# Two Conformer-style layers: feed-forward, convolution, windowed attention and memory attention

A Trainium2 kernel in Tile, and a series of changes to it. Each change is traced through the code, then its result is given.

The kernel keeps the residual `h` in SBUF with features on partitions and runs two layers, each a feed-forward, a mixer (gated convolution, windowed attention, attention over a memory) and a second feed-forward. Each weight block is loaded by DMA into a "raw" tile and split into a high and a low F32R part, and `mm3` forms a product from three matmuls accumulated in PSUM. ScalarE does the activations and many evacuations, VectorE the elementwise work and reductions, and GpSimd the `pow` and some elementwise work on SBUF tiles. All buffers are tagged tiles: a tag owns a fixed number of slots for the whole kernel, a tile takes a slot at its first write and gives it back after its last accessor. Semaphores follow from the recorded reads and writes, so correctness turns on whether the slots fit the memory and whether every waiting tile can obtain one.

## The inputs

The reference program's inputs, by name, type and shape:

~~~text
x: float32 [1, 512, 1024]
mem: float32 [1, 256, 1024]
positions: int32 [1, 512]
ffn1_norm: float32 [2, 1024]
ffn1_w1: float32 [2, 1024, 2816]
ffn1_w3: float32 [2, 1024, 2816]
ffn1_w2: float32 [2, 2816, 1024]
mix_norm: float32 [2, 1024]
w_in: float32 [2, 1024, 1664]
conv_w: float32 [2, 31, 384]
conv_b: float32 [2, 384]
conv_ln_g: float32 [2, 384]
conv_ln_b: float32 [2, 384]
swa_q_norm: float32 [2, 64]
swa_k_norm: float32 [2, 64]
swa_sinks: float32 [2, 6]
mem_norm: float32 [2, 1024]
w_mem_kv: float32 [2, 1024, 512]
mem_q_norm: float32 [2, 64]
mem_k_norm: float32 [2, 64]
w_out: float32 [2, 1024, 1024]
ffn2_norm: float32 [2, 1024]
ffn2_w1: float32 [2, 1024, 2816]
ffn2_w3: float32 [2, 1024, 2816]
ffn2_w2: float32 [2, 2816, 1024]
final_norm: float32 [2, 1024]
~~~

## The kernel

This version passes the check below.

~~~python
import math
from contextlib import ExitStack, nullcontext
import numpy as np
import concourse.bass as bass
import concourse.tile as tile
from concourse import mybir
from concourse._compat import with_exitstack
F32 = mybir.dt.float32
F32R = mybir.dt.float32r
I32 = mybir.dt.int32
AF = mybir.ActivationFunctionType
ALU = mybir.AluOpType
AX = mybir.AxisListType
ALL = slice(None)
P = 128
D = 1024
S = 512
L = 2
MEM = 256
KD = D // P
NT = S // P
FF = 2816
NF = FF // P
QUARTERS = ((0, 6), (6, 6), (12, 5), (17, 5))
CC = 3
TAPS = 31
PAD = TAPS - 1
CCH = 384
NH = 6
NM = 4
HD = 64
EPS = 1e-6
NEG = -1e30
HEADS = (0, 3, 1, 4, 2, 5)
N_FFN1, N_MIX, N_FFN2, N_FIN, N_MEM = range(5)
UNIT = 1024
NC_SMALL = CC * TAPS + 3 * CC
ROW = 4 * HD + NH
PI2 = 2.0 * math.pi
MAGIC = 12582912.0
POOL_TAPS = 0
FILL = ()
ORDER = "c0 c1 q v c2 w0 r0 w1 r1 w2 r2 w3 r3 t0 t1 t2 s"
def cut(v, bits):
    m, e = math.frexp(v)
    return math.ldexp(math.floor(m * 2**bits), e - bits)
def parts(v):
    a = cut(v, 12)
    b = cut(v - a, 12)
    return a, b, float(np.float32(v - a - b))
@with_exitstack
def trunk(ctx: ExitStack, tc: tile.TileContext, xT, memT, pos, w1a, w3a, w2a, w1b, w3b, w2b,
          wconv, wqk, wvm, wmem, wout, gains, small, rows, consts, out):
    nc = tc.nc
    V, G, A, T = nc.vector, nc.gpsimd, nc.scalar, nc.tensor
    const = ctx.enter_context(tc.tile_pool(name="const", bufs=1))
    res = ctx.enter_context(tc.tile_pool(name="res", bufs=1))
    wst = ctx.enter_context(tc.tile_pool(name="wst", bufs=4))
    gp = ctx.enter_context(tc.tile_pool(name="gp", bufs=8))
    tmp = ctx.enter_context(tc.tile_pool(name="tmp", bufs=4))
    sml = ctx.enter_context(tc.tile_pool(name="sml", bufs=4))
    ps_mm = ctx.enter_context(tc.tile_pool(name="ps_mm", bufs=3, space=bass.MemoryType.PSUM))
    ps_ax = ctx.enter_context(tc.tile_pool(name="ps_ax", bufs=2, space=bass.MemoryType.PSUM))
    turn = [0]
    def mm():
        turn[0] += 1
        return bank([P, S], "mm" if turn[0] % 4 else "cf")
    def bank(shape, tag):
        if tag == "mm":
            return ps_mm.tile(shape, F32, tag=tag, name=tag)
        return ps_ax.tile(shape, F32, tag=tag, name=tag, bufs=1 if tag == "cf" else 2)
    def tm(name, tag="t", bufs=None):
        return tmp.tile([P, S], F32, tag=tag, name=name, **({"bufs": bufs} if bufs else {}))
    def sm(n, name, tag="s", bufs=12):
        return sml.tile([P, 8], F32, tag=tag, name=name, bufs=bufs)[:, 0:n]
    h = res.tile([P, KD, S], F32, name="h")
    for k in range(0, KD, 2):
        A.dma_start(h[:, k : k + 2, :], xT[:, k : k + 2, :])
    gn = const.tile([P, L, 5, KD], F32, name="gn")
    G.dma_start(gn, gains)
    cst = const.tile([P, P + 256 + 32], F32, name="cst")
    G.dma_start(cst, consts)
    ident = cst[:, 0:P]
    mask = cst[:, P : P + 256]
    invf = cst[:, P + 256 : P + 288]
    par = const.tile([P, L, NC_SMALL], F32, name="par")
    G.dma_start(par, small)
    rw = const.tile([P, L, ROW], F32, name="rw")
    G.dma_start(rw, rows)
    posi = const.tile([P, NT], I32, name="posi")
    G.dma_start(posi, pos)
    onesq = const.tile([P, P], F32, name="onesq")
    V.memset(onesq, 1.0)
    nhalf = const.tile([P, 8], F32, name="nhalf")
    V.memset(nhalf, -0.5)
    ypad = const.tile([P, CC, PAD + S], F32, name="ypad")
    G.memset(ypad[:, :, 0:PAD], 0.0)
    onec = onesq[:, 0:1]
    nsink = const.tile([P, L, NH], F32, name="nsink")
    V.tensor_scalar(out=nsink, in0=rw[:, :, 4 * HD : 4 * HD + NH], scalar1=-1.0, scalar2=None, op0=ALU.mult)
    def split(hi, lo, x, on):
        A.activation(hi, x, AF.Copy)
        on.tensor_tensor(out=lo, in0=x, in1=hi.bitcast(F32), op=ALU.subtract)
    def split_scaled(hi, lo, x, col):
        A.activation(hi, x, AF.Copy, scale=col)
        V.scalar_tensor_tensor(out=lo, in0=x, scalar=col, in1=hi.bitcast(F32), op0=ALU.mult, op1=ALU.subtract)
    def raw_tile(src, cols):
        raw = wst.tile([P, UNIT], F32, tag="raw", name="raw", bufs=3)
        nc.sync.dma_start(raw[:, 0:cols], src)
        return raw
    def pair():
        return (wst.tile([P, UNIT], F32R, tag="whi", name="whi"), wst.tile([P, UNIT], F32R, tag="wlo", name="wlo"))
    def weights(src, cols, on):
        raw = raw_tile(src, cols)
        hi, lo = pair()
        split(hi[:, 0:cols], lo[:, 0:cols], raw[:, 0:cols], on)
        return hi, lo
    def mm3(ps, a, b, first, last):
        T.matmul(ps, a[0], b[0], start=first, stop=False)
        T.matmul(ps, a[0], b[1], start=False, stop=False)
        T.matmul(ps, a[1], b[0], start=False, stop=last)
    def at(p, *idx):
        return tuple(x[idx] for x in p)
    def blk(k, n=P):
        return slice(k * n, (k + 1) * n)
    def project(ps, w, x):
        for k in range(KD):
            mm3(ps, at(w, ALL, blk(k)), at(x, ALL, k, ALL), k == 0, k == KD - 1)
    def rsq(v, n):
        r = sm(n, f"rsq{n}")
        G.tensor_tensor(out=r, in0=v, in1=nhalf[:, 0:n], op=ALU.pow)
        return r
    def col_sums(acc, n):
        ss = bank([P, 4], "cf")
        for t in range(n):
            T.matmul(ss[:, t : t + 1], acc[:, blk(t)], onec, start=True, stop=True)
        return ss
    def rms_cols(acc, n, width):
        ss = col_sums(acc, n)
        v = sm(n, f"ms{n}")
        V.tensor_scalar(out=v, in0=ss[:, 0:n], scalar1=1.0 / width, scalar2=EPS, op0=ALU.mult, op1=ALU.add)
        return rsq(v, n)
    def spread(r, tag):
        dg = tm("dg", "sq", 2).rearrange("p (t q) -> p t q", t=NT)
        V.tensor_tensor(out=dg, in0=ident.unsqueeze(1).to_broadcast([P, NT, P]),
                        in1=r.unsqueeze(2).to_broadcast([P, NT, P]), op=ALU.mult)
        pr = bank([P, S], "pt")
        T.matmul(pr, onesq, dg.rearrange("p t q -> p (t q)"), start=True, stop=True)
        R = res.tile([P, S], F32, tag=tag, name=tag)
        A.activation(R, pr, AF.Copy)
        return R
    class Stat:
        def __init__(self, tag, n=S):
            self.acc, self.tag, self.n = None, tag, n
        def add(self, src, scale=1.0):
            if self.acc is None:
                self.acc = res.tile([P, S], F32, tag=self.tag, name=self.tag)[:, 0 : self.n]
                A.activation(self.acc, src, AF.Square, scale=scale)
                return
            sq = tm("sq", "sq", 2)[:, 0 : self.n]
            A.activation(sq, src, AF.Square, scale=scale)
            V.tensor_tensor(out=self.acc, in0=self.acc, in1=sq, op=ALU.add)
    def operand():
        return (res.tile([P, KD, S], F32R, tag="xhi", name="xhi"), res.tile([P, KD, S], F32R, tag="xlo", name="xlo"))
    class Next:
        def __init__(self, gain, *stats):
            self.x, self.gain, self.stats = operand(), gain, stats
        def __call__(self, d):
            split_scaled(self.x[0][:, d, :], self.x[1][:, d, :], h[:, d, :], self.gain[:, d : d + 1])
            for s, scale in self.stats:
                s.add(h[:, d, :], 1.0 if scale is None else scale[:, d : d + 1])
    def ffn(l, w1, w3, w2, x, R, last, aside=None):
        def up(f):
            pp = []
            for w in (w1, w3):
                ps = mm()
                project(ps, weights(w[l, f], 1024, V), x)
                pp.append(ps)
            u, g = tm("u", "pr", 3), tm("g")
            V.tensor_tensor(out=u, in0=pp[0], in1=R, op=ALU.mult)
            A.activation(u, u, AF.Silu)
            V.tensor_tensor(out=g, in0=pp[1], in1=R, op=ALU.mult)
            V.tensor_tensor(out=g, in0=g, in1=u, op=ALU.mult)
            hi, lo = gp.tile([P, S], F32R, tag="ghi", name="ghi"), gp.tile([P, S], F32R, tag="glo", name="glo")
            split(hi, lo, g, V)
            return hi, lo
        g = {}
        for n, (f0, nf) in enumerate(QUARTERS):
            ahead = 1 if n + 1 < len(QUARTERS) else 0
            for f in range(f0, f0 + nf + ahead):
                if f not in g:
                    g[f] = up(f)
            for d in range(KD):
                w = weights(w2[l, d, :, f0 * P : (f0 + nf) * P], nf * P, V)
                ps = mm()
                for j in range(nf):
                    mm3(ps, at(w, ALL, blk(j)), g[f0 + j], j == 0, j == nf - 1)
                V.scalar_tensor_tensor(out=h[:, d, :], in0=ps, scalar=0.5, in1=h[:, d, :], op0=ALU.mult, op1=ALU.add)
                if not ahead:
                    last(d)
            if aside and not n:
                aside()
    cs = const.tile([P, NT, 32], F32, name="cs")
    sn = const.tile([P, NT, 32], F32, name="sn")
    def rope_tables():
        n = [P, NT, 32]
        w1, w2 = tm("rope1"), tm("rope2")
        a, a1, a0, k, r, q, z, ang = (x[:, blk(i)].rearrange("p (t e) -> p t e", t=NT) for x in (w1, w2) for i in range(4))
        def rnd(dst, src, mul):
            V.tensor_scalar(out=dst, in0=src, scalar1=mul, scalar2=MAGIC, op0=ALU.mult, op1=ALU.add)
            V.tensor_scalar(out=dst, in0=dst, scalar1=-MAGIC, scalar2=None, op0=ALU.add)
        def mad(dst, x, c, y):
            V.scalar_tensor_tensor(out=dst, in0=x, scalar=c, in1=y, op0=ALU.mult, op1=ALU.add)
        pf = sm(NT, "pf")
        V.tensor_copy(pf, posi)
        V.tensor_tensor(out=ang, in0=invf.unsqueeze(1).to_broadcast(n), in1=pf.unsqueeze(2).to_broadcast(n), op=ALU.mult)
        C = parts(PI2)
        rnd(a, ang, 1.0 / 4096)
        mad(r, a, -4096.0, ang)
        rnd(a1, a, 1.0 / 1024)
        mad(a0, a1, -1024.0, a)
        rnd(k, r, 1.0 / PI2)
        for c in C:
            mad(r, k, -c, r)
        for x, unit in ((a0, 4096.0), (a1, 4096.0 * 1024.0)):
            Q = parts(math.fmod(unit, PI2))
            rnd(k, x, math.fmod(unit, PI2) / PI2)
            V.tensor_scalar(out=q, in0=x, scalar1=Q[0], scalar2=None, op0=ALU.mult)
            mad(q, k, -C[0], q)
            for i in (1, 2):
                V.tensor_scalar(out=z, in0=x, scalar1=Q[i], scalar2=None, op0=ALU.mult)
                mad(z, k, -C[i], z)
                V.tensor_tensor(out=q, in0=q, in1=z, op=ALU.add)
            V.tensor_tensor(out=r, in0=r, in1=q, op=ALU.add)
        def fold(dst, shift):
            V.tensor_scalar(out=dst, in0=r, scalar1=shift, scalar2=None, op0=ALU.add)
            rnd(k, dst, 1.0 / PI2)
            for c in C:
                mad(dst, k, -c, dst)
            V.tensor_scalar(out=dst, in0=dst, scalar1=3.1415925, scalar2=-3.1415925, op0=ALU.min, op1=ALU.max)
        fold(q, 0.0)
        fold(z, math.pi / 2)
        A.activation(sn, q, AF.Sin)
        A.activation(cs, z, AF.Sin)
    qT = res.tile([P, CC, S], F32, name="qT")
    kz = res.tile([P, 2, S], F32, name="kz")
    qmT = res.tile([P, 2, S], F32, name="qmT")
    vn = res.tile([P, NT, P], F32, name="vn")
    mz = res.tile([P, 2, 2, MEM], F32, name="mz")
    for i in range(2):
        G.memset(kz[blk(1 - i, HD), i, :], 0.0)
        G.memset(mz[blk(1 - i, HD), :, i, :], 0.0)
    mvn = res.tile([P, 2, 256], F32, name="mvn")
    cv = res.tile([P, CC, S], F32, name="cv")
    rmem = const.tile([P, 2], F32, name="rmem")
    def heads(x):
        return x.rearrange("p (h e) -> p h e", e=HD)
    def head_scale(ps, col, n):
        sq = tm("hsq", "sq", 2)[:, 0 : n * HD]
        A.activation(sq, ps, AF.Square, scale=col)
        ss, v = sm(n, f"hs{n}"), sm(n, f"hv{n}")
        V.tensor_reduce(out=ss, in_=heads(sq), axis=AX.X, op=ALU.add)
        V.tensor_scalar(out=v, in0=ss, scalar1=1.0 / HD, scalar2=EPS, op0=ALU.mult, op1=ALU.add)
        return rsq(v, n)
    def per_head(x, r, n):
        V.tensor_tensor(out=heads(x), in0=heads(x), in1=r.unsqueeze(2).to_broadcast([P, n, HD]), op=ALU.mult)
    def row(l, i):
        return rw[:, l, i * HD : (i + 1) * HD]
    cg = res.tile([P, NT, 2, 2, 32], F32, name="cg")
    sg = res.tile([P, NT, 2, 2, 32], F32, name="sg")
    gmem = const.tile([P, HD], F32, name="gmem")
    def tables(l):
        n = [P, NT, 2, 32]
        for i in range(2):
            g = row(l, i).rearrange("p (s e) -> p s e", s=2)
            V.tensor_tensor(out=cg[:, :, i], in0=cs.unsqueeze(2).to_broadcast(n), in1=g.unsqueeze(1).to_broadcast(n), op=ALU.mult)
            for half, sign in ((0, -1.0), (1, 1.0)):
                V.scalar_tensor_tensor(out=sg[:, :, i, half], in0=sn, scalar=sign,
                                       in1=g[:, 1 - half : 2 - half, :].to_broadcast([P, NT, 32]), op0=ALU.mult, op1=ALU.mult)
        V.tensor_tensor(out=gmem, in0=row(l, 2), in1=row(l, 3), op=ALU.mult)
    def to_columns(dst, src, n):
        pt = bank([P, n, P], "pt")
        for c in range(n):
            T.transpose(pt[:, c, :], src[:, blk(c)], ident)
        if dst is not None:
            A.activation(dst, pt[:, 0 : dst.shape[1], :], AF.Copy)
        return pt
    def memory(l):
        st = Stat("st", MEM) if l == 0 else None
        pp = [bank([P, S], "po") for _ in range(2)]
        for i in range(2):
            raw = raw_tile(memT[:, 4 * i : 4 * i + 4, :], 1024)
            m = pair()
            for k in range(4):
                c = blk(k, MEM)
                split_scaled(m[0][:, c], m[1][:, c], raw[:, c], gn[:, l, N_MEM, 4 * i + k : 4 * i + k + 1])
                if st:
                    st.add(raw[:, c])
            for n in range(2):
                w = weights(wmem[l, 2 * i + n], 1024, V)
                for t in range(2):
                    for j in range(2):
                        k = 2 * n + j
                        mm3(pp[t], at(m, ALL, slice(k * MEM + t * P, k * MEM + t * P + P)), at(w, ALL, blk(j, 512)),
                            not i and not k, i == 1 and k == 3)
        if st:
            V.tensor_copy(rmem, rms_cols(st.acc, 2, D))
        for t in range(2):
            A.activation(mvn[:, t, :], pp[t][:, 256:512], AF.Copy, scale=rmem[:, t : t + 1])
            q = tm("mk")[:, 0:256]
            A.activation(q, pp[t][:, 0:256], AF.Copy, scale=rmem[:, t : t + 1])
            r = head_scale(pp[t][:, 0:256], rmem[:, t : t + 1], NM)
            per_head(q, r, NM)
            V.tensor_tensor(out=heads(q), in0=heads(q), in1=gmem.unsqueeze(1).to_broadcast([P, NM, HD]), op=ALU.mult)
            pt = to_columns(None, q, 2)
            for i in range(2):
                e = blk(i, HD)
                A.activation(mz[e, :, i, blk(t)], pt[e], AF.Copy, scale=-(HD**-0.5))
    def prepare(l):
        if l == 0:
            rope_tables()
        tables(l)
        memory(l)
    def mixer(l, x, R, rc, last):
        o = CC * TAPS
        conv_w = par[:, l, 0:o].rearrange("p (c j) -> p c j", c=CC)
        conv_b, ln_g, ln_b = (par[:, l, o + i * CC : o + (i + 1) * CC] for i in range(3))
        sink = rw[:, l, 4 * HD : 4 * HD + NH]
        y = [(gp.tile([P, S], F32R, tag="ghi", name="yhi"), gp.tile([P, S], F32R, tag="glo", name="ylo")) for _ in range(KD)]
        marks = {}
        after = tc.issue_after
        def conv_in(c, hold=None):
            pp = []
            for i in range(2):
                ps = bank([P, S], "cf") if c in FILL else mm()
                with after(marks[hold[i]].ins) if hold else nullcontext():
                    project(ps, weights(wconv[l, c, i], 1024, G), x)
                pp.append(ps)
            u, s = ypad[:, c, PAD:], tm("gate", "cv", 2)
            V.tensor_tensor(out=u, in0=pp[0], in1=R, op=ALU.mult)
            V.tensor_tensor(out=s, in0=pp[1], in1=R, op=ALU.mult)
            A.activation(s, s, AF.Sigmoid)
            V.tensor_tensor(out=u, in0=u, in1=s, op=ALU.mult)
        def queries():
            ww = [weights(wqk[l, i], 1024, G) for i in range(4)]
            for t in range(NT):
                ps = mm()
                for k in range(KD):
                    mm3(ps, at(x, ALL, k, blk(t)), at(ww[k // 2], ALL, blk(k % 2, 512)), k == 0, k == KD - 1)
                q = tm("q")
                A.activation(q, ps, AF.Copy, scale=rc[:, t : t + 1])
                r = head_scale(ps, rc[:, t : t + 1], 8)
                q2 = tm("q2")
                qv, q2v = (z.rearrange("p (h s e) -> p h s e", s=2, e=32) for z in (q, q2))
                for i, (h0, n) in enumerate(((0, NH), (NH, 2))):
                    for half in range(2):
                        G.tensor_tensor(out=q2v[:, h0 : h0 + n, half, :], in0=qv[:, h0 : h0 + n, 1 - half, :],
                                        in1=sg[:, t, i, half].unsqueeze(1).to_broadcast([P, n, 32]), op=ALU.mult)
                for i, (h0, n) in enumerate(((0, NH), (NH, 2))):
                    z = heads(q)[:, h0 : h0 + n, :]
                    V.tensor_tensor(out=z, in0=z, in1=cg[:, t, i].rearrange("p s e -> p (s e)").unsqueeze(1).to_broadcast([P, n, HD]),
                                    op=ALU.mult)
                V.tensor_tensor(out=q, in0=q, in1=q2, op=ALU.add)
                per_head(q, r, 8)
                pt = to_columns(qT[:, :, blk(t)], q, 4)
                for i in range(2):
                    e = blk(i, HD)
                    A.activation(kz[e, i, blk(t)], pt[e, CC, :], AF.Copy, scale=-(HD**-0.5))
        def values():
            ww = [weights(wvm[l, i], 768, G) for i in range(4)]
            for t in range(NT):
                ps = mm()
                for k in range(KD):
                    mm3(ps[:, 0:CCH], at(x, ALL, k, blk(t)), at(ww[k // 2], ALL, blk(k % 2, CCH)), k == 0, k == KD - 1)
                A.activation(vn[:, t, :], ps[:, 256:CCH], AF.Copy, scale=rc[:, t : t + 1])
                q = tm("mq")[:, 0:256]
                A.activation(q, ps[:, 0:256], AF.Copy, scale=rc[:, t : t + 1])
                per_head(q, head_scale(ps[:, 0:256], rc[:, t : t + 1], NM), NM)
                to_columns(qmT[:, :, blk(t)], q, 2)
        def weighted(c, nk, scores, nm, den, values, po):
            pr = tm("pr", "pr", 3).rearrange("p (i k) -> p i k", i=2)
            for i in range(2):
                n = 2 * c + i
                A.activation(pr[:, i, 0 : nk * P], scores[:, i, 0 : nk * P], AF.Exp, bias=nm[:, n : n + 1], scale=-1.0,
                             accum_out=den[:, n : n + 1])
            pt = bank([P, 2, 2, P], "pt")
            for i in range(2):
                for j in range(nk):
                    T.transpose(pt[:, i, j, :], pr[:, i, blk(j)], ident)
            ptb = tm("ptb", "ptb", 2).rearrange("p (i j q) -> p i j q", i=2, j=2)
            A.activation(ptb[:, :, 0:nk, :], pt[:, :, 0:nk, :], AF.Copy)
            for i in range(2):
                for j in range(nk):
                    T.matmul(po[:, 2 * c + i, :], ptb[:, i, j, :], values(j, i), start=(j == 0), stop=(j == nk - 1))
        def attended(b, c0, c1, po, rd):
            n = 2 * (c1 - c0)
            z = tmp.tile([P, (c1 - c0) * P], F32, tag=f"yn{c0}", name="yn", bufs=2)
            V.tensor_tensor(out=heads(z), in0=po, in1=rd.unsqueeze(2).to_broadcast([P, n, HD]), op=ALU.mult)
            pt = bank([P, c1 - c0, P], "cf")
            for c in range(c1 - c0):
                T.transpose(pt[:, c, :], z[:, blk(c)], ident)
            for c in range(c1 - c0):
                hi, lo = at(y[CC + c0 + c], ALL, blk(b))
                split(hi, lo, pt[:, c, :], V)
        def window(b):
            nk = 2 if b else 1
            b0, W = b - nk + 1, nk * P
            nm, es, den, rd = (sm(NH, f"a{n}", "a", 16) for n in range(4))
            po = bank([P, NH, HD], "po")
            for c in range(CC):
                ps = bank([P, 2, 256], "mm")
                m = T.matmul(ps[:, :, 0:W], qT[:, c, blk(b)], kz[:, :, b0 * P : b0 * P + W], start=True, stop=True)
                marks.setdefault(f"w{b}", m)
                for i in range(2):
                    n = 2 * c + i
                    V.tensor_tensor_reduce(out=ps[:, i, 0:W], in0=ps[:, i, 0:W], in1=mask[:, 256 - W : 256], scale=1.0,
                                           scalar=nsink[:, l, n : n + 1], op0=ALU.add, op1=ALU.min, accum_out=nm[:, n : n + 1])
                weighted(c, nk, ps, nm, den, lambda j, i: vn[:, b0 + j, blk(i, HD)], po)
            V.tensor_tensor(out=es, in0=sink, in1=nm, op=ALU.add)
            A.activation(es, es, AF.Exp)
            V.tensor_tensor(out=den, in0=den, in1=es, op=ALU.add)
            V.reciprocal(rd, den)
            attended(b, 0, CC, po, rd)
        def recall(b):
            nm, den, rd = (sm(NM, f"m{n}", "a", 16) for n in range(3))
            po = bank([P, NM, HD], "po")
            for c in range(2):
                ps = bank([P, 2, 256], "mm")
                m = T.matmul(ps, qmT[:, c, blk(b)], mz[:, c], start=True, stop=True)
                marks.setdefault(f"r{b}", m)
                V.tensor_reduce(out=nm[:, 2 * c : 2 * c + 2], in_=ps, axis=AX.X, op=ALU.min)
                weighted(c, 2, ps, nm, den, lambda j, i: mvn[:, j, blk(2 * c + i, HD)], po)
            V.reciprocal(rd, den)
            attended(b, CC, CC + 2, po, rd)
        def taps(c):
            def at_tap(j):
                return ypad[:, c, j : j + S], conv_w[:, c, j : j + 1]
            first = TAPS - POOL_TAPS
            y_, w_ = at_tap(0)
            V.tensor_scalar(out=cv[:, c, :], in0=y_, scalar1=w_, scalar2=conv_b[:, c : c + 1], op0=ALU.mult, op1=ALU.add)
            for j in range(1, first):
                y_, w_ = at_tap(j)
                V.scalar_tensor_tensor(out=cv[:, c, :], in0=y_, scalar=w_, in1=cv[:, c, :], op0=ALU.mult, op1=ALU.add)
            if POOL_TAPS:
                acc = tm("tap", "cv", 2)
                for j in range(first, TAPS):
                    y_, w_ = at_tap(j)
                    z = acc if j == first else tm("tap2", "tap2", 1)
                    G.tensor_scalar(out=z, in0=y_, scalar1=w_, scalar2=None, op0=ALU.mult)
                    if j > first:
                        G.tensor_tensor(out=acc, in0=acc, in1=z, op=ALU.add)
                V.tensor_tensor(out=cv[:, c, :], in0=cv[:, c, :], in1=acc, op=ALU.add)
        def swish():
            s1 = tm("ln1", "cv", 2)
            G.tensor_tensor(out=s1, in0=cv[:, 0, :], in1=cv[:, 1, :], op=ALU.add)
            G.tensor_tensor(out=s1, in0=s1, in1=cv[:, 2, :], op=ALU.add)
            pm = bank([P, S], "pt")
            T.matmul(pm, onesq, s1, start=True, stop=True)
            st = Stat("st")
            for c in range(CC):
                V.scalar_tensor_tensor(out=cv[:, c, :], in0=pm, scalar=-1.0 / CCH, in1=cv[:, c, :], op0=ALU.mult, op1=ALU.add)
                st.add(cv[:, c, :])
            RL = spread(rms_cols(st.acc, NT, CCH), "RL")
            for c in range(CC):
                s = tm("swish", "cv", 2)
                V.tensor_tensor(out=s, in0=cv[:, c, :], in1=RL, op=ALU.mult)
                A.activation(s, s, AF.Silu, scale=ln_g[:, c : c + 1], bias=ln_b[:, c : c + 1])
                split(y[c][0], y[c][1], s, V)
        for step in ORDER.split():
            f = {"c": conv_in, "q": queries, "v": values, "w": window, "r": recall, "t": taps, "s": swish}[step[0]]
            if "@" in step:
                conv_in(int(step[1]), step[3:].split(","))
            else:
                f(*map(int, step[1:]))
        oo = []
        for d in range(KD):
            w = weights(wout[l, d, :, CCH:], 640, G)
            ps = bank([P, S], ("mm", "mm", "mm", "cf", "po", "po", "pt", "pt")[d])
            for n in range(5):
                mm3(ps, at(w, ALL, blk(n)), y[CC + n], n == 0, False)
            oo.append(ps)
        for d in range(KD):
            w = weights(wout[l, d, :, 0:CCH], CCH, G)
            for n in range(CC):
                mm3(oo[d], at(w, ALL, blk(n)), y[n], False, n == CC - 1)
            V.tensor_tensor(out=h[:, d, :], in0=oo[d], in1=h[:, d, :], op=ALU.add)
            last(d)
    st = Stat("st")
    nxt = Next(gn[:, 0, N_FFN1], (st, None))
    for d in range(KD):
        nxt(d)
    R = spread(rms_cols(st.acc, NT, D), "R")
    for l in range(L):
        x, st = nxt.x, Stat("st")
        nxt = None
        def into(gain, *stats):
            def last(d):
                nonlocal nxt
                if d == 0:
                    nxt = Next(gain, *stats)
                nxt(d)
            return last
        ffn(l, w1a, w3a, w2a, x, R, into(gn[:, l, N_MIX], (st, None)), lambda: prepare(l))
        rc = const.tile([P, NT], F32, tag="rc", name="rc")
        V.tensor_copy(rc, rms_cols(st.acc, NT, D))
        R = spread(rc, "R")
        st = Stat("st")
        mixer(l, nxt.x, R, rc, into(gn[:, l, N_FFN2], (st, None)))
        R = spread(rms_cols(st.acc, NT, D), "R")
        st, st2 = Stat("st"), None
        if l + 1 < L:
            st2 = Stat("RL")
            gg = const.tile([P, KD], F32, name="gg")
            V.tensor_tensor(out=gg, in0=gn[:, l, N_FIN, :], in1=gn[:, l + 1, N_FFN1, :], op=ALU.mult)
            last = into(gg, (st, None), (st2, gn[:, l, N_FIN]))
        else:
            def last(d):
                st.add(h[:, d, :])
        ffn(l, w1b, w3b, w2b, nxt.x, R, last)
        rf = rms_cols(st.acc, NT, D)
        if st2:
            ss = col_sums(st2.acc, NT)
            v, r2 = sm(NT, "v2"), sm(NT, "r2")
            V.tensor_tensor(out=v, in0=rf, in1=rf, op=ALU.mult)
            V.tensor_tensor(out=v, in0=ss, in1=v, op=ALU.mult)
            V.tensor_scalar(out=v, in0=v, scalar1=1.0 / D, scalar2=EPS, op0=ALU.mult, op1=ALU.add)
            V.tensor_tensor(out=r2, in0=rsq(v, NT), in1=rf, op=ALU.mult)
            R = spread(r2, "R")
        RF = spread(rf, "RL")
        for d in range(KD):
            V.scalar_tensor_tensor(out=h[:, d, :], in0=h[:, d, :], scalar=gn[:, l, N_FIN, d : d + 1], in1=RF,
                                   op0=ALU.mult, op1=ALU.mult)
            if l + 1 == L:
                nc.sync.dma_start(out[:, d, :], h[:, d, :])
def _laid_out(i):
    f = lambda n: np.asarray(i[n])
    cols = lambda a: a.reshape(a.shape[:-1] + (-1, P))
    a = {}
    a["xT"] = f("x").reshape(S, KD, P).transpose(2, 1, 0)
    a["memT"] = f("mem").reshape(MEM, KD, P).transpose(2, 1, 0)
    a["pos"] = f("positions").reshape(NT, P).T
    for s, n in (("a", "ffn1"), ("b", "ffn2")):
        for w in ("1", "3"):
            a["w" + w + s] = f(n + "_w" + w).reshape(L, KD, P, NF, P).transpose(0, 3, 2, 1, 4).reshape(L, NF, P, D)
        a["w2" + s] = f(n + "_w2").reshape(L, NF, P, KD, P).transpose(0, 3, 2, 1, 4).reshape(L, KD, P, FF)
    w = f("w_in")
    o = np.cumsum([0, CCH, CCH, CCH, P, P, 256])
    ua, ug, q, k, v, qm = (w[:, :, o[n] : o[n + 1]] for n in range(6))
    a["wconv"] = np.stack([ua, ug]).reshape(2, L, KD, P, CC, P).transpose(1, 4, 0, 3, 2, 5).reshape(L, CC, 2, P, D)
    q = q.reshape(L, D, NH, HD)[:, :, list(HEADS)].reshape(L, D, CCH)
    def rows2(m):
        n = m.shape[-1]
        return m.reshape(L, 4, 2, P, n).transpose(0, 1, 3, 2, 4).reshape(L, 4, P, 2 * n)
    a["wqk"] = rows2(np.concatenate([q, k], -1))
    a["wvm"] = rows2(np.concatenate([qm, v], -1))
    a["wmem"] = rows2(f("w_mem_kv"))
    wo = f("w_out")
    sw = wo[:, CCH : 2 * CCH].reshape(L, NH, HD, D)[:, list(HEADS)].reshape(L, CCH, D)
    wo = np.concatenate([wo[:, :CCH], sw, wo[:, 2 * CCH :]], 1)
    a["wout"] = wo.reshape(L, KD, P, KD, P).transpose(0, 3, 2, 1, 4).reshape(L, KD, P, D)
    g = np.stack([f(n) for n in ("ffn1_norm", "mix_norm", "ffn2_norm", "final_norm", "mem_norm")], 1)
    a["gains"] = g.reshape(L, 5, KD, P).transpose(3, 0, 1, 2)
    c3 = lambda n: f(n).reshape(L, CC, P).transpose(2, 0, 1)
    cw = f("conv_w").reshape(L, TAPS, CC, P).transpose(3, 0, 2, 1).reshape(P, L, CC * TAPS)
    a["small"] = np.concatenate([cw, c3("conv_b"), c3("conv_ln_g"), c3("conv_ln_b")], -1)
    r = np.concatenate([f("swa_q_norm"), f("swa_k_norm"), f("mem_q_norm"), f("mem_k_norm"), f("swa_sinks")[:, list(HEADS)]], -1)
    a["rows"] = np.broadcast_to(r, (P, L, ROW))
    qi, kj = np.arange(P)[:, None] + P, np.arange(2 * P)[None]
    band = (qi - kj >= 0) & (qi - kj < P)
    invf = (10000.0 ** (-np.arange(0, HD, 2) / HD)).astype(np.float32)
    a["consts"] = np.concatenate([np.eye(P), np.where(band, 0.0, -NEG), np.broadcast_to(invf, (P, 32))], 1).astype(np.float32)
    return {n: np.ascontiguousarray(v) for n, v in a.items()}
def kernel(**inputs):
    import concourse.bacc as bacc
    from concourse.bass_utils import run_bass_kernel_spmd
    nc = bacc.Bacc("TRN2", target_bir_lowering=False, num_devices=1)
    laid = _laid_out(inputs)
    args = {n: nc.dram_tensor(f"in_{n}", a.shape, mybir.dt.from_np(a.dtype), kind="ExternalInput").ap() for n, a in laid.items()}
    out = nc.dram_tensor("out_0", (P, KD, S), F32, kind="ExternalOutput").ap()
    with tile.TileContext(nc, schedule_with_timeline_sim=True) as tc:
        trunk(tc, out=out, **args)
    r = run_bass_kernel_spmd(nc, [{f"in_{n}": a for n, a in laid.items()}], core_ids=[0])
    got = r.results[0]["out_0"]
    return np.ascontiguousarray(got.transpose(2, 1, 0)).reshape(1, S, D)
~~~

## The check

Each version is built for the chip and then run in the instruction-level simulator with its race detector on. The run must end, and the outputs must be finite and agree with the reference within bounds. A version can fail by a data race (a PSUM bank conflict among them), a semaphore race, a deadlock, NaN or inf, wrong values, a read of memory that it has not written, or a refusal by the build. The simulator fills memory that was never written with NaN and refuses most reads of bytes that still belong to an earlier tile. Tile gives a tile its slot at its first write; tiles of one tag take their slots in the order in which the code first writes them, while other ready work may be reordered; a deadlock over slots is found when the kernel is built.

## Change 1, to the kernel above

~~~diff
--- before.py
+++ after.py
@@ -468,14 +468,11 @@
                 split(y[c][0], y[c][1], s, V)
         for step in ORDER.split():
             f = {"c": conv_in, "q": queries, "v": values, "w": window, "r": recall, "t": taps, "s": swish}[step[0]]
-            if "@" in step:
-                conv_in(int(step[1]), step[3:].split(","))
-            else:
-                f(*map(int, step[1:]))
+            f(*map(int, step[1:]))
         oo = []
         for d in range(KD):
             w = weights(wout[l, d, :, CCH:], 640, G)
-            ps = bank([P, S], ("mm", "mm", "mm", "cf", "po", "po", "pt", "pt")[d])
+            ps = (mm, mm, *(lambda t=t: bank([P, S], t) for t in ("sc", "sc", "pt", "pt", "po", "po")))[d]()
             for n in range(5):
                 mm3(ps, at(w, ALL, blk(n)), y[CC + n], n == 0, False)
             oo.append(ps)
~~~

The change drops the "@" branch of the step loop and draws the eight `oo` accumulators from two `mm()` calls and pairs of "sc", "pt" and "po" tiles. Two things are to be checked: whether the two `mm()` results find free slots while all eight `oo` tiles are open, and whether the slots of "mm", "cf", "pt", "po" and "sc" together fit PSUM's eight banks.

`mm()` hands out "mm", or "cf" at every fourth turn, so two consecutive calls take either two "mm" tiles or one of each. "mm" has three slots and "cf" one. Earlier holders are read by work that precedes the loop: for example, `conv_in` reads its pair with `V.tensor_tensor`, `window` and `recall` read their "mm" scores with VectorE reductions and `AF.Exp` activations, `attended` reads its "cf" tile in `split`, and `col_sums` is read in `rms_cols`. None of these readers depends on `oo`, so the first two accumulators do find slots.

`ps_mm` has `bufs=3`. In `ps_ax`, `bank` passes `bufs=1 if tag == "cf" else 2`. "cf" is still requested by `col_sums`, `attended` and `mm`; "pt" and "po" are requested as well; `oo[2]` and `oo[3]` now add "sc". That is 1 + 2 + 2 + 2 = 7 slots, each padded to one 2 KiB bank.

PSUM has eight banks per partition (the Trainium skill, "PSUM — Partial Sum Buffer"). A tag's slots are reserved for the whole kernel, so 3 + 7 = 10 banks are asked for. `ps_ax` cannot be placed beside `ps_mm`.

Verdict: the build refuses it.

Result: the version was refused by the build.

~~~text
ValueError: Not enough space for pool "ps_ax" with 14 kb per partition, max_allocated=0 in MemoryType.PSUM. There was 5 banks left
  Pool allocated at kernel.py:63
  line 578, in kernel: trunk(tc, out=out, **args)
~~~

## Change 2, to the kernel above

~~~diff
--- before.py
+++ after.py
@@ -59,16 +59,12 @@
     gp = ctx.enter_context(tc.tile_pool(name="gp", bufs=8))
     tmp = ctx.enter_context(tc.tile_pool(name="tmp", bufs=4))
     sml = ctx.enter_context(tc.tile_pool(name="sml", bufs=4))
-    ps_mm = ctx.enter_context(tc.tile_pool(name="ps_mm", bufs=3, space=bass.MemoryType.PSUM))
+    ps_mm = ctx.enter_context(tc.tile_pool(name="ps_mm", bufs=2, space=bass.MemoryType.PSUM))
     ps_ax = ctx.enter_context(tc.tile_pool(name="ps_ax", bufs=2, space=bass.MemoryType.PSUM))
-    turn = [0]
     def mm():
-        turn[0] += 1
-        return bank([P, S], "mm" if turn[0] % 4 else "cf")
+        return ps_mm.tile([P, S], F32, tag="mm", name="mm")
     def bank(shape, tag):
-        if tag == "mm":
-            return ps_mm.tile(shape, F32, tag=tag, name=tag)
-        return ps_ax.tile(shape, F32, tag=tag, name=tag, bufs=1 if tag == "cf" else 2)
+        return ps_ax.tile(shape, F32, tag=tag, name=tag)
     def tm(name, tag="t", bufs=None):
         return tmp.tile([P, S], F32, tag=tag, name=name, **({"bufs": bufs} if bufs else {}))
     def sm(n, name, tag="s", bufs=12):
@@ -131,7 +127,7 @@
         G.tensor_tensor(out=r, in0=v, in1=nhalf[:, 0:n], op=ALU.pow)
         return r
     def col_sums(acc, n):
-        ss = bank([P, 4], "cf")
+        ss = bank([P, 4], "po")
         for t in range(n):
             T.matmul(ss[:, t : t + 1], acc[:, blk(t)], onec, start=True, stop=True)
         return ss
@@ -396,7 +392,7 @@
             n = 2 * (c1 - c0)
             z = tmp.tile([P, (c1 - c0) * P], F32, tag=f"yn{c0}", name="yn", bufs=2)
             V.tensor_tensor(out=heads(z), in0=po, in1=rd.unsqueeze(2).to_broadcast([P, n, HD]), op=ALU.mult)
-            pt = bank([P, c1 - c0, P], "cf")
+            pt = bank([P, c1 - c0, P], "pt")
             for c in range(c1 - c0):
                 T.transpose(pt[:, c, :], z[:, blk(c)], ident)
             for c in range(c1 - c0):
@@ -408,9 +404,8 @@
             nm, es, den, rd = (sm(NH, f"a{n}", "a", 16) for n in range(4))
             po = bank([P, NH, HD], "po")
             for c in range(CC):
-                ps = bank([P, 2, 256], "mm")
-                m = T.matmul(ps[:, :, 0:W], qT[:, c, blk(b)], kz[:, :, b0 * P : b0 * P + W], start=True, stop=True)
-                marks.setdefault(f"w{b}", m)
+                ps = bank([P, 2, 256], "sc")
+                T.matmul(ps[:, :, 0:W], qT[:, c, blk(b)], kz[:, :, b0 * P : b0 * P + W], start=True, stop=True)
                 for i in range(2):
                     n = 2 * c + i
                     V.tensor_tensor_reduce(out=ps[:, i, 0:W], in0=ps[:, i, 0:W], in1=mask[:, 256 - W : 256], scale=1.0,
~~~

The change gives `mm()` its own two-slot pool, sends every `bank` tag to `ps_ax` with two slots, and retags `col_sums`, `attended` and the `window` scores. Two things are to be checked: whether all tags still requested from `ps_mm` and `ps_ax` fit eight banks, and whether `col_sums` can obtain a "po" slot while both `pp` tiles of `memory` are open.

After the diff `bank` is only `return ps_ax.tile(shape, F32, tag=tag, name=tag)`, so each tag passed to it owns two slots in `ps_ax`, whatever its name. `recall` still has `ps = bank([P, 2, 256], "mm")`, and the `oo` line still lists `("mm", "mm", "mm", "cf", "po", "po", "pt", "pt")`. With `window` on "sc", the tags of `ps_ax` are "mm", "cf", "sc", "pt" and "po": 5 × 2 = 10 banks. `ps_mm` adds two for `mm()`. The twelve banks exceed the eight of PSUM; `ps_ax` by itself already does.

In `memory` at `l == 0` both `pp` tiles hold the two "po" slots, and `rms_cols(st.acc, 2, D)` asks for a third through `bank([P, 4], "po")`. The readers of `pp` use `rmem`, which comes from that third tile. This is a second fault, a circle over slots.

The first is met first: slots must have a place in PSUM before instructions can be scheduled onto them, and `ps_ax` gets none.

Verdict: the build refuses it.

Result: the version was refused by the build.

~~~text
ValueError: Not enough space for pool "ps_ax" with 20 kb per partition, max_allocated=0 in MemoryType.PSUM. There was 6 banks left
  Pool allocated at kernel.py:63
  line 576, in kernel: trunk(tc, out=out, **args)
~~~

## Change 3, to the kernel above

~~~diff
--- before.py
+++ after.py
@@ -1,5 +1,5 @@
 import math
-from contextlib import ExitStack, nullcontext
+from contextlib import ExitStack
 import numpy as np
 import concourse.bass as bass
 import concourse.tile as tile
@@ -39,8 +39,7 @@
 PI2 = 2.0 * math.pi
 MAGIC = 12582912.0
 POOL_TAPS = 0
-FILL = ()
-ORDER = "c0 c1 q v c2 w0 r0 w1 r1 w2 r2 w3 r3 t0 t1 t2 s"
+ORDER = "c0 q v w0 r0 w1 r1 w2 r2 w3 r3 c1 c2 t0 t1 t2 s"
 def cut(v, bits):
     m, e = math.frexp(v)
     return math.ldexp(math.floor(m * 2**bits), e - bits)
@@ -59,16 +58,12 @@
     gp = ctx.enter_context(tc.tile_pool(name="gp", bufs=8))
     tmp = ctx.enter_context(tc.tile_pool(name="tmp", bufs=4))
     sml = ctx.enter_context(tc.tile_pool(name="sml", bufs=4))
-    ps_mm = ctx.enter_context(tc.tile_pool(name="ps_mm", bufs=3, space=bass.MemoryType.PSUM))
+    ps_mm = ctx.enter_context(tc.tile_pool(name="ps_mm", bufs=2, space=bass.MemoryType.PSUM))
     ps_ax = ctx.enter_context(tc.tile_pool(name="ps_ax", bufs=2, space=bass.MemoryType.PSUM))
-    turn = [0]
     def mm():
-        turn[0] += 1
-        return bank([P, S], "mm" if turn[0] % 4 else "cf")
+        return ps_mm.tile([P, S], F32, tag="mm", name="mm")
     def bank(shape, tag):
-        if tag == "mm":
-            return ps_mm.tile(shape, F32, tag=tag, name=tag)
-        return ps_ax.tile(shape, F32, tag=tag, name=tag, bufs=1 if tag == "cf" else 2)
+        return ps_ax.tile(shape, F32, tag=tag, name=tag)
     def tm(name, tag="t", bufs=None):
         return tmp.tile([P, S], F32, tag=tag, name=name, **({"bufs": bufs} if bufs else {}))
     def sm(n, name, tag="s", bufs=12):
@@ -131,7 +126,7 @@
         G.tensor_tensor(out=r, in0=v, in1=nhalf[:, 0:n], op=ALU.pow)
         return r
     def col_sums(acc, n):
-        ss = bank([P, 4], "cf")
+        ss = bank([P, 4], "po")
         for t in range(n):
             T.matmul(ss[:, t : t + 1], acc[:, blk(t)], onec, start=True, stop=True)
         return ss
@@ -144,7 +139,7 @@
         dg = tm("dg", "sq", 2).rearrange("p (t q) -> p t q", t=NT)
         V.tensor_tensor(out=dg, in0=ident.unsqueeze(1).to_broadcast([P, NT, P]),
                         in1=r.unsqueeze(2).to_broadcast([P, NT, P]), op=ALU.mult)
-        pr = bank([P, S], "pt")
+        pr = bank([P, S], "sc")
         T.matmul(pr, onesq, dg.rearrange("p t q -> p (t q)"), start=True, stop=True)
         R = res.tile([P, S], F32, tag=tag, name=tag)
         A.activation(R, pr, AF.Copy)
@@ -327,14 +322,11 @@
         conv_b, ln_g, ln_b = (par[:, l, o + i * CC : o + (i + 1) * CC] for i in range(3))
         sink = rw[:, l, 4 * HD : 4 * HD + NH]
         y = [(gp.tile([P, S], F32R, tag="ghi", name="yhi"), gp.tile([P, S], F32R, tag="glo", name="ylo")) for _ in range(KD)]
-        marks = {}
-        after = tc.issue_after
-        def conv_in(c, hold=None):
+        def conv_in(c):
             pp = []
             for i in range(2):
-                ps = bank([P, S], "cf") if c in FILL else mm()
-                with after(marks[hold[i]].ins) if hold else nullcontext():
-                    project(ps, weights(wconv[l, c, i], 1024, G), x)
+                ps = mm()
+                project(ps, weights(wconv[l, c, i], 1024, G), x)
                 pp.append(ps)
             u, s = ypad[:, c, PAD:], tm("gate", "cv", 2)
             V.tensor_tensor(out=u, in0=pp[0], in1=R, op=ALU.mult)
@@ -396,7 +388,7 @@
             n = 2 * (c1 - c0)
             z = tmp.tile([P, (c1 - c0) * P], F32, tag=f"yn{c0}", name="yn", bufs=2)
             V.tensor_tensor(out=heads(z), in0=po, in1=rd.unsqueeze(2).to_broadcast([P, n, HD]), op=ALU.mult)
-            pt = bank([P, c1 - c0, P], "cf")
+            pt = bank([P, c1 - c0, P], "pt")
             for c in range(c1 - c0):
                 T.transpose(pt[:, c, :], z[:, blk(c)], ident)
             for c in range(c1 - c0):
@@ -405,12 +397,11 @@
         def window(b):
             nk = 2 if b else 1
             b0, W = b - nk + 1, nk * P
-            nm, es, den, rd = (sm(NH, f"a{n}", "a", 16) for n in range(4))
+            nm, es, den, rd = (sm(NH, f"a{n}") for n in range(4))
             po = bank([P, NH, HD], "po")
             for c in range(CC):
-                ps = bank([P, 2, 256], "mm")
-                m = T.matmul(ps[:, :, 0:W], qT[:, c, blk(b)], kz[:, :, b0 * P : b0 * P + W], start=True, stop=True)
-                marks.setdefault(f"w{b}", m)
+                ps = bank([P, 2, 256], "sc")
+                T.matmul(ps[:, :, 0:W], qT[:, c, blk(b)], kz[:, :, b0 * P : b0 * P + W], start=True, stop=True)
                 for i in range(2):
                     n = 2 * c + i
                     V.tensor_tensor_reduce(out=ps[:, i, 0:W], in0=ps[:, i, 0:W], in1=mask[:, 256 - W : 256], scale=1.0,
@@ -422,12 +413,11 @@
             V.reciprocal(rd, den)
             attended(b, 0, CC, po, rd)
         def recall(b):
-            nm, den, rd = (sm(NM, f"m{n}", "a", 16) for n in range(3))
+            nm, den, rd = (sm(NM, f"m{n}") for n in range(3))
             po = bank([P, NM, HD], "po")
             for c in range(2):
-                ps = bank([P, 2, 256], "mm")
-                m = T.matmul(ps, qmT[:, c, blk(b)], mz[:, c], start=True, stop=True)
-                marks.setdefault(f"r{b}", m)
+                ps = bank([P, 2, 256], "sc")
+                T.matmul(ps, qmT[:, c, blk(b)], mz[:, c], start=True, stop=True)
                 V.tensor_reduce(out=nm[:, 2 * c : 2 * c + 2], in_=ps, axis=AX.X, op=ALU.min)
                 weighted(c, 2, ps, nm, den, lambda j, i: mvn[:, j, blk(2 * c + i, HD)], po)
             V.reciprocal(rd, den)
@@ -454,7 +444,7 @@
             s1 = tm("ln1", "cv", 2)
             G.tensor_tensor(out=s1, in0=cv[:, 0, :], in1=cv[:, 1, :], op=ALU.add)
             G.tensor_tensor(out=s1, in0=s1, in1=cv[:, 2, :], op=ALU.add)
-            pm = bank([P, S], "pt")
+            pm = bank([P, S], "sc")
             T.matmul(pm, onesq, s1, start=True, stop=True)
             st = Stat("st")
             for c in range(CC):
@@ -468,14 +458,11 @@
                 split(y[c][0], y[c][1], s, V)
         for step in ORDER.split():
             f = {"c": conv_in, "q": queries, "v": values, "w": window, "r": recall, "t": taps, "s": swish}[step[0]]
-            if "@" in step:
-                conv_in(int(step[1]), step[3:].split(","))
-            else:
-                f(*map(int, step[1:]))
+            f(*map(int, step[1:]))
         oo = []
         for d in range(KD):
             w = weights(wout[l, d, :, CCH:], 640, G)
-            ps = bank([P, S], ("mm", "mm", "mm", "cf", "po", "po", "pt", "pt")[d])
+            ps = (mm, mm, *(lambda t=t: bank([P, S], t) for t in ("sc", "sc", "pt", "pt", "po", "po")))[d]()
             for n in range(5):
                 mm3(ps, at(w, ALL, blk(n)), y[CC + n], n == 0, False)
             oo.append(ps)
~~~

The change regroups PSUM into two slots each of "mm", "sc", "pt" and "po", moves `c1` and `c2` behind attention, and puts the `window` and `recall` statistics in tag "s". Two things are to be checked: whether twelve "s" slots cover every statistic alive at once, and whether the "po" tile of `col_sums` can get a slot while `memory` holds its two `pp` tiles.

`sm` gives tag "s" twelve slots, taken in the order of first writes. `window` writes `nm`, `den`, `es`, `rd`; `recall` writes `nm`, `den`, `rd`; `head_scale` writes `ss`, `v` and the `rsq` result. The longest chain ends layer 0: the mean square, `rf`, `v2`, a second `rsq` result and `r2`, five tiles. No "s" tile needs a tile beyond its own chain for its release, so twelve slots suffice.

`ps_ax` gives "po" two slots. `memory` runs `pp = [bank([P, S], "po") for _ in range(2)]`, and its `mm3` calls write both tiles, so no "po" slot is free. At `l == 0` comes `V.tensor_copy(rmem, rms_cols(st.acc, 2, D))`, whose `col_sums` opens `ss = bank([P, 4], "po")`, a third tile, later in code order.

The first matmul into `ss` waits for `pp[0]` or `pp[1]` to be released. Both are read only by activations with `scale=rmem[:, t : t + 1]`. `rmem` waits for `rms_cols`, which waits for `ss`. Reordering other ready work frees neither slot; the circle is closed.

Verdict: it deadlocks.

Result: the version deadlocked.

~~~text
DeadlockException: Deadlock detected!
Tile po_1069 (needed by I-1070, InstMatmult from kernel.py::131) is waiting for a slot of tag 'po' (without tag= or offset=, a tile's tag is its name) of pool 'ps_ax' (bufs=2); all of that tag's slots are held by po_948, po_949.
Tile mm_1257 (needed by I-1264, InstMatmult from kernel.py::114) is waiting for a slot of tag 'mm' (without tag= or offset=, a tile's tag is its name) of pool 'ps_mm' (bufs=2); all of that tag's slots are held by mm_1144, mm_1216.
Tile whi_1404 (needed by I-1406, InstActivation from kernel.py::97) is waiting for a slot of tag 'whi' (without tag= or offset=, a tile's tag is its name) of pool 'wst' (bufs=4); all of that tag's slots are held by whi_1260, whi_1291, whi_1332, whi_1363.
[cut]
~~~

## Change 4, to the kernel above

~~~diff
--- before.py
+++ after.py
@@ -1,5 +1,5 @@
 import math
-from contextlib import ExitStack, nullcontext
+from contextlib import ExitStack
 import numpy as np
 import concourse.bass as bass
 import concourse.tile as tile
@@ -39,8 +39,7 @@
 PI2 = 2.0 * math.pi
 MAGIC = 12582912.0
 POOL_TAPS = 0
-FILL = ()
-ORDER = "c0 c1 q v c2 w0 r0 w1 r1 w2 r2 w3 r3 t0 t1 t2 s"
+ORDER = "c0 q v w0 r0 w1 r1 w2 r2 w3 r3 c1 c2 t0 t1 t2 s"
 def cut(v, bits):
     m, e = math.frexp(v)
     return math.ldexp(math.floor(m * 2**bits), e - bits)
@@ -59,16 +58,12 @@
     gp = ctx.enter_context(tc.tile_pool(name="gp", bufs=8))
     tmp = ctx.enter_context(tc.tile_pool(name="tmp", bufs=4))
     sml = ctx.enter_context(tc.tile_pool(name="sml", bufs=4))
-    ps_mm = ctx.enter_context(tc.tile_pool(name="ps_mm", bufs=3, space=bass.MemoryType.PSUM))
+    ps_mm = ctx.enter_context(tc.tile_pool(name="ps_mm", bufs=2, space=bass.MemoryType.PSUM))
     ps_ax = ctx.enter_context(tc.tile_pool(name="ps_ax", bufs=2, space=bass.MemoryType.PSUM))
-    turn = [0]
     def mm():
-        turn[0] += 1
-        return bank([P, S], "mm" if turn[0] % 4 else "cf")
+        return ps_mm.tile([P, S], F32, tag="mm", name="mm")
     def bank(shape, tag):
-        if tag == "mm":
-            return ps_mm.tile(shape, F32, tag=tag, name=tag)
-        return ps_ax.tile(shape, F32, tag=tag, name=tag, bufs=1 if tag == "cf" else 2)
+        return ps_ax.tile(shape, F32, tag=tag, name=tag)
     def tm(name, tag="t", bufs=None):
         return tmp.tile([P, S], F32, tag=tag, name=name, **({"bufs": bufs} if bufs else {}))
     def sm(n, name, tag="s", bufs=12):
@@ -131,7 +126,7 @@
         G.tensor_tensor(out=r, in0=v, in1=nhalf[:, 0:n], op=ALU.pow)
         return r
     def col_sums(acc, n):
-        ss = bank([P, 4], "cf")
+        ss = bank([P, 4], "pt")
         for t in range(n):
             T.matmul(ss[:, t : t + 1], acc[:, blk(t)], onec, start=True, stop=True)
         return ss
@@ -144,7 +139,7 @@
         dg = tm("dg", "sq", 2).rearrange("p (t q) -> p t q", t=NT)
         V.tensor_tensor(out=dg, in0=ident.unsqueeze(1).to_broadcast([P, NT, P]),
                         in1=r.unsqueeze(2).to_broadcast([P, NT, P]), op=ALU.mult)
-        pr = bank([P, S], "pt")
+        pr = bank([P, S], "sc")
         T.matmul(pr, onesq, dg.rearrange("p t q -> p (t q)"), start=True, stop=True)
         R = res.tile([P, S], F32, tag=tag, name=tag)
         A.activation(R, pr, AF.Copy)
@@ -327,14 +322,11 @@
         conv_b, ln_g, ln_b = (par[:, l, o + i * CC : o + (i + 1) * CC] for i in range(3))
         sink = rw[:, l, 4 * HD : 4 * HD + NH]
         y = [(gp.tile([P, S], F32R, tag="ghi", name="yhi"), gp.tile([P, S], F32R, tag="glo", name="ylo")) for _ in range(KD)]
-        marks = {}
-        after = tc.issue_after
-        def conv_in(c, hold=None):
+        def conv_in(c):
             pp = []
             for i in range(2):
-                ps = bank([P, S], "cf") if c in FILL else mm()
-                with after(marks[hold[i]].ins) if hold else nullcontext():
-                    project(ps, weights(wconv[l, c, i], 1024, G), x)
+                ps = mm()
+                project(ps, weights(wconv[l, c, i], 1024, G), x)
                 pp.append(ps)
             u, s = ypad[:, c, PAD:], tm("gate", "cv", 2)
             V.tensor_tensor(out=u, in0=pp[0], in1=R, op=ALU.mult)
@@ -396,7 +388,7 @@
             n = 2 * (c1 - c0)
             z = tmp.tile([P, (c1 - c0) * P], F32, tag=f"yn{c0}", name="yn", bufs=2)
             V.tensor_tensor(out=heads(z), in0=po, in1=rd.unsqueeze(2).to_broadcast([P, n, HD]), op=ALU.mult)
-            pt = bank([P, c1 - c0, P], "cf")
+            pt = bank([P, c1 - c0, P], "pt")
             for c in range(c1 - c0):
                 T.transpose(pt[:, c, :], z[:, blk(c)], ident)
             for c in range(c1 - c0):
@@ -408,9 +400,8 @@
             nm, es, den, rd = (sm(NH, f"a{n}", "a", 16) for n in range(4))
             po = bank([P, NH, HD], "po")
             for c in range(CC):
-                ps = bank([P, 2, 256], "mm")
-                m = T.matmul(ps[:, :, 0:W], qT[:, c, blk(b)], kz[:, :, b0 * P : b0 * P + W], start=True, stop=True)
-                marks.setdefault(f"w{b}", m)
+                ps = bank([P, 2, 256], "sc")
+                T.matmul(ps[:, :, 0:W], qT[:, c, blk(b)], kz[:, :, b0 * P : b0 * P + W], start=True, stop=True)
                 for i in range(2):
                     n = 2 * c + i
                     V.tensor_tensor_reduce(out=ps[:, i, 0:W], in0=ps[:, i, 0:W], in1=mask[:, 256 - W : 256], scale=1.0,
@@ -425,9 +416,8 @@
             nm, den, rd = (sm(NM, f"m{n}", "a", 16) for n in range(3))
             po = bank([P, NM, HD], "po")
             for c in range(2):
-                ps = bank([P, 2, 256], "mm")
-                m = T.matmul(ps, qmT[:, c, blk(b)], mz[:, c], start=True, stop=True)
-                marks.setdefault(f"r{b}", m)
+                ps = bank([P, 2, 256], "sc")
+                T.matmul(ps, qmT[:, c, blk(b)], mz[:, c], start=True, stop=True)
                 V.tensor_reduce(out=nm[:, 2 * c : 2 * c + 2], in_=ps, axis=AX.X, op=ALU.min)
                 weighted(c, 2, ps, nm, den, lambda j, i: mvn[:, j, blk(2 * c + i, HD)], po)
             V.reciprocal(rd, den)
@@ -454,7 +444,7 @@
             s1 = tm("ln1", "cv", 2)
             G.tensor_tensor(out=s1, in0=cv[:, 0, :], in1=cv[:, 1, :], op=ALU.add)
             G.tensor_tensor(out=s1, in0=s1, in1=cv[:, 2, :], op=ALU.add)
-            pm = bank([P, S], "pt")
+            pm = bank([P, S], "sc")
             T.matmul(pm, onesq, s1, start=True, stop=True)
             st = Stat("st")
             for c in range(CC):
@@ -468,14 +458,11 @@
                 split(y[c][0], y[c][1], s, V)
         for step in ORDER.split():
             f = {"c": conv_in, "q": queries, "v": values, "w": window, "r": recall, "t": taps, "s": swish}[step[0]]
-            if "@" in step:
-                conv_in(int(step[1]), step[3:].split(","))
-            else:
-                f(*map(int, step[1:]))
+            f(*map(int, step[1:]))
         oo = []
         for d in range(KD):
             w = weights(wout[l, d, :, CCH:], 640, G)
-            ps = bank([P, S], ("mm", "mm", "mm", "cf", "po", "po", "pt", "pt")[d])
+            ps = (mm, mm, *(lambda t=t: bank([P, S], t) for t in ("sc", "sc", "pt", "pt", "po", "po")))[d]()
             for n in range(5):
                 mm3(ps, at(w, ALL, blk(n)), y[CC + n], n == 0, False)
             oo.append(ps)
~~~

The change regroups PSUM into two slots each of "mm", "sc", "pt" and "po", puts `col_sums` on "pt", and moves `c1` and `c2` behind attention. Two things are to be checked: whether `col_sums` can get a "pt" slot at each call, including inside `memory`, and whether the eight `oo` tiles can all be open at once with every earlier holder released.

`col_sums` opens one "pt" tile, of two slots, and one VectorE instruction reads it: `V.tensor_scalar` in `rms_cols`, or `V.tensor_tensor(out=v, in0=ss, in1=v, op=ALU.mult)` at the end of layer 0. In `memory` the `pp` pair sits on "po", and both `to_columns(None, q, 2)` calls come later in the code, so `ss` finds "pt" free. The other "pt" tiles are evacuated by `A.activation` in `to_columns`, `memory`, `queries` and `weighted`, by `split` in `attended`, and by the `h` update for `oo`. None of these reads needs a later "pt" tile, so a slot always returns.

The tags left are "mm", "sc", "pt" and "po", two slots each: eight banks. `oo` takes two of each. The previous holders are the `conv_in` pairs, `pm`, the `spread` and `col_sums` tiles and the attention tiles; all come earlier in code order, and none of their readers uses `oo`.

Each `oo` tile is 512 × 4 B, one whole bank. A `first_mm` clears the written-bits of one bank only (the Trainium skill, "PSUM — Partial Sum Buffer"), so the open sums survive until `y[0]` to `y[2]` are added.

Verdict: it passes the check.

Result: the version passed the check.

## Change 5, on top of change 4

~~~diff
--- before.py
+++ after.py
@@ -413,7 +413,7 @@
             V.reciprocal(rd, den)
             attended(b, 0, CC, po, rd)
         def recall(b):
-            nm, den, rd = (sm(NM, f"m{n}", "a", 16) for n in range(3))
+            nm, den, rd = (sm(NM, f"m{n}") for n in range(3))
             po = bank([P, NM, HD], "po")
             for c in range(2):
                 ps = bank([P, 2, 256], "sc")
~~~

The change moves `nm`, `den` and `rd` of `recall` from tag "a" with sixteen slots to the default tag "s" with twelve. Two things are to be checked: whether the "s" slots suffice for these tiles beside those of `head_scale`, `rsq` and `rms_cols`, and whether `nm` and `den` keep their slots until their last reads in `weighted` and `V.reciprocal`.

`sm(NM, f"m{n}")` now uses the defaults `tag="s", bufs=12`, while `window` stays on "a" with sixteen. Inside one `recall` the first writes on "s" are `nm`, `den`, `rd`, with no other "s" tile between. `head_scale` takes three (`ss`, `v` and the `rsq` result), `rms_cols` two, and the end of layer 0 chains five up to `r2`. Each chain frees its oldest tile without needing a tile past its own end, and five is below twelve. The four `recall` calls fill twelve slots exactly; the mean square in `swish` then takes a slot that one of these tiles gives back, and none of their readers depends on `swish`.

`nm` is written two columns at a time by `V.tensor_reduce` and last read as `bias=nm[:, n : n + 1]` for `n` = 3. `den` receives columns 0 to 3 through `accum_out`, and `V.reciprocal(rd, den)` reads those four. A slot is released only after every accessor of its tile, so both tiles live to these lines. `rd` lives until the `V.tensor_tensor` in `attended`.

Verdict: it passes the check.

Result: the version passed the check.

## Change 6, on top of change 5

~~~diff
--- before.py
+++ after.py
@@ -66,8 +66,8 @@
         return ps_ax.tile(shape, F32, tag=tag, name=tag)
     def tm(name, tag="t", bufs=None):
         return tmp.tile([P, S], F32, tag=tag, name=name, **({"bufs": bufs} if bufs else {}))
-    def sm(n, name, tag="s", bufs=12):
-        return sml.tile([P, 8], F32, tag=tag, name=name, bufs=bufs)[:, 0:n]
+    def sm(n, tag):
+        return sml.tile([P, n], F32, tag=tag, name=tag)
     h = res.tile([P, KD, S], F32, name="h")
     for k in range(0, KD, 2):
         A.dma_start(h[:, k : k + 2, :], xT[:, k : k + 2, :])
@@ -126,7 +126,7 @@
         G.tensor_tensor(out=r, in0=v, in1=nhalf[:, 0:n], op=ALU.pow)
         return r
     def col_sums(acc, n):
-        ss = bank([P, 4], "pt")
+        ss = bank([P, 4], "po")
         for t in range(n):
             T.matmul(ss[:, t : t + 1], acc[:, blk(t)], onec, start=True, stop=True)
         return ss
@@ -397,7 +397,7 @@
         def window(b):
             nk = 2 if b else 1
             b0, W = b - nk + 1, nk * P
-            nm, es, den, rd = (sm(NH, f"a{n}", "a", 16) for n in range(4))
+            nm, es, den, rd = (sm(NH, f"a{n}") for n in range(4))
             po = bank([P, NH, HD], "po")
             for c in range(CC):
                 ps = bank([P, 2, 256], "sc")
~~~

The change makes `sm` allocate exact-width tiles under one tag per name with the pool's four slots, passes such names in `window`, and moves `col_sums` from "pt" to "po". Two things are to be checked: whether `col_sums` can get a "po" slot while `memory` still needs both `pp` tiles, and whether four slots per `sm` tag, such as "rsq4", cover all its live tiles.

In `memory` at `l == 0` the two `pp` tiles hold both "po" slots, and `col_sums` now asks for a third. Their readers scale by `rmem`, which needs `col_sums`: a circle over slots, found only by scheduling.

`sm(n, tag)` gives each name four slots. The most loaded, "rsq4", has two live tiles where `rf` waits for `r2`, so four cover it.

The names are `rsq2`, `rsq4`, `rsq8`, `ms2`, `ms4`, `pf`, `hs4`, `hs8`, `hv4`, `hv8`, `a0` to `a3`, `m0` to `m2`, `v2`, `r2`: 19 tags. An SBUF tile is padded to 32 bytes per partition, so exact widths save nothing and `sml` needs 19 × 4 × 32 = 2432 bytes. The other pools take 13472 (`const`), 88064 (`res`), 45056 (`wst`), 32768 (`gp`) and 31744 (`tmp`), together 211104. The Trainium skill ("SBUF — State Buffer") leaves about 208 KiB. At most about 1,900 remain, fewer than 2432. Slots need addresses before scheduling, so `sml` fails ahead of the circle.

Verdict: the build refuses it.

Result: the version was refused by the build.

~~~text
ValueError: Not enough space for pool "sml" with 2.375 kb per partition, max_allocated=0 in MemoryType.SB. There was 1.6875 kb per partition left
  Pool allocated at kernel.py:60
  line 568, in kernel: trunk(tc, out=out, **args)
~~~
